# A change to a kernel

A Trainium2 kernel in Tile for eight cores. Each change is traced through the code before it is run; then its result is given, and at the end why.

## The inputs

From the reference program:

~~~python
D_MODEL = 1024
BATCH = 1
SEQ = 256
DEPTH = 2
CTX_LEN = 256
GRID_W = 64
N_MIXERS = 2
N_HEADS = 8
HEAD_DIM = 64
V_DIM = 2 * HEAD_DIM
QK_WIDTH = N_HEADS * 2 * HEAD_DIM
V_WIDTH = N_HEADS * V_DIM
ROPE_THETA = 10000.0
ROPE_PAIRS = HEAD_DIM // 4
N_FOURIER_GROUPS = 4
FOURIER_GROUP = D_MODEL // N_FOURIER_GROUPS
D_FF = 2816
N_MOD = 9
Q_BLOCK = 128
EPS = 1e-6
N_ATTN_LAYERS = (DEPTH + N_MIXERS - 1) // N_MIXERS
N_FOURIER_LAYERS = DEPTH // N_MIXERS
kernel_name = "hybrid_diffattn_fnet_macaron_dit_block"
_drawn_inputs = setup_float32
def setup_float32(seed: int = 0) -> dict:
    key = jax.random.key(0)
    ks = jax.random.split(key, 24)
    nrm = jax.random.normal
    f32 = jnp.float32
    NA, NF = N_ATTN_LAYERS, N_FOURIER_LAYERS
    return {
        "x": nrm(ks[0], (BATCH, SEQ, D_MODEL), f32),
        "c": nrm(ks[1], (BATCH, D_MODEL), f32),
        "ctx": nrm(ks[2], (BATCH, CTX_LEN, D_MODEL), f32),
        "c_ctx": nrm(ks[3], (D_MODEL,), f32),
        "norm_g": 1.0 + 0.05 * nrm(ks[4], (DEPTH, 3, D_MODEL), f32),
        "w_mod": 0.5 * nrm(ks[5], (DEPTH, D_MODEL, N_MOD * D_MODEL), f32) * D_MODEL ** -0.5,
        "b_mod": 0.01 * nrm(ks[6], (DEPTH, N_MOD * D_MODEL), f32),
        "ffn1_w_gu": nrm(ks[7], (DEPTH, D_MODEL, 2 * D_FF), f32) * D_MODEL ** -0.5,
        "ffn1_w_d": nrm(ks[8], (DEPTH, D_FF, D_MODEL), f32) * D_FF ** -0.5,
        "ffn2_w_gu": nrm(ks[9], (DEPTH, D_MODEL, 2 * D_FF), f32) * D_MODEL ** -0.5,
        "ffn2_w_d": nrm(ks[10], (DEPTH, D_FF, D_MODEL), f32) * D_FF ** -0.5,
        "attn_w_qkv": nrm(ks[11], (NA, D_MODEL, 2 * QK_WIDTH + V_WIDTH), f32) * D_MODEL ** -0.5,
        "attn_w_o": nrm(ks[12], (NA, V_WIDTH, D_MODEL), f32) * V_WIDTH ** -0.5,
        "attn_q_g": 1.0 + 0.05 * nrm(ks[13], (NA, HEAD_DIM), f32),
        "attn_k_g": 1.0 + 0.05 * nrm(ks[14], (NA, HEAD_DIM), f32),
        "attn_lam_q1": 0.1 * nrm(ks[15], (NA, HEAD_DIM), f32),
        "attn_lam_k1": 0.1 * nrm(ks[16], (NA, HEAD_DIM), f32),
        "attn_lam_q2": 0.1 * nrm(ks[17], (NA, HEAD_DIM), f32),
        "attn_lam_k2": 0.1 * nrm(ks[18], (NA, HEAD_DIM), f32),
        "attn_sub_g": 1.0 + 0.05 * nrm(ks[19], (NA, V_DIM), f32),
        "fourier_w": nrm(ks[20], (NF, D_MODEL, D_MODEL), f32) * D_MODEL ** -0.5,
    }
def setup_float32(seed=0):
    import zlib
    import numpy as np
    out = dict(_drawn_inputs(seed))
    spreads = {}
    factors = {'norm_g': 2.694,
     'b_mod': 3.318,
     'attn_q_g': 8.0,
     'attn_k_g': 8.0,
     'attn_lam_q1': 6.559,
     'attn_lam_k1': 8.0,
     'attn_lam_q2': 6.974,
     'attn_lam_k2': 8.0,
     'attn_sub_g': 4.837}
    for name, (base, spread) in spreads.items():
        noise = np.random.default_rng([zlib.crc32(name.encode()), seed]).standard_normal(out[name].shape)
        drawn = base * np.exp(spread * noise) if base else spread * noise
        out[name] = __import__('jax').numpy.asarray(drawn.astype(out[name].dtype))
    for name, factor in factors.items():
        out[name] = (out[name] * factor).astype(out[name].dtype)
    return out
def setup_inputs():
    return {k: jnp.asarray(v).astype(jnp.bfloat16) for k, v in setup_float32(0).items()}
~~~

## The kernel

This version passes the check below. Parts that the changes do not touch are left out, as marked.

~~~python
import math
import numpy as np
import ml_dtypes
import concourse.bass as bass
from concourse import mybir
A8 = ("core_a", "core_b", "hbm")
ALU = mybir.AluOpType
AF = mybir.ActivationFunctionType
AX = mybir.AxisListType
F32, F16, BF, I32 = mybir.dt.float32, mybir.dt.float16, mybir.dt.bfloat16, mybir.dt.int32
GRP = [list(range(8))]
FF = 352
MT = ((0, 128), (128, 128), (256, 96))
def input_shard_spec():
    return {
        "c": (None, A8),
        "c_ctx": (A8,),
        "w_mod": (None, A8, None),
        "ffn1_w_d": (None, A8, None),
        "ffn2_w_d": (None, A8, None),
        "attn_w_o": (None, A8, None),
        "fourier_w": (None, None, A8),
    }
def _consts():
    n = np.arange(256)
    ang = 2 * np.pi * np.outer(n, n) / 256
    C = (np.cos(ang) / 16).reshape(2, 128, 256).transpose(1, 0, 2).reshape(128, 512)
    S = (np.sin(ang) / 16).reshape(2, 128, 256).transpose(1, 0, 2).reshape(128, 512)
# ... lines 29 to 37 left out
    cols = np.tile(np.arange(64, dtype=np.float32), 4)
# ... lines 39 to 41 left out
    ct = np.zeros((128, 256), np.float32)
    st = np.zeros((128, 256), np.float32)
    for p in range(128):
        ax, hh, i = (p // 32) % 2, (p // 16) % 2, p % 16
        ct[p] = cos[:, ax, i]
        st[p] = sin[:, ax, i] * (-1.0 if hh == 0 else 1.0)
    kf = np.concatenate([ct, st], axis=1).astype(np.float32)
    return k16, kbf, kf
def kernel(tc, ins, outs):
    nc = tc.nc
    V, S, P, T, Y = nc.vector, nc.scalar, nc.gpsimd, nc.tensor, nc.sync
    ET = mybir.EngineType
    NOSYNC = mybir.DependencyInfo(mybir.DependencyClass.NoSync, mybir.DependencyReason.DATA)
    SYNC = mybir.DependencyInfo(mybir.DependencyClass.Sync, mybir.DependencyReason.DATA)
# ... lines 56 to 58 left out
    with tc.sbuf_pool(name="sb", bufs=1) as sb, tc.sbuf_pool(name="wk", bufs=2) as wk, tc.psum_pool(name="ps", bufs=1) as ps, tc.manual_schedule(engines={ET.PE, ET.Activation, ET.DVE, ET.SP, ET.Pool}):
        def bank(tag, bufs, dt=F32):
            return ps.tile([128, 512] if dt == F32 else [128, 1024], dt, tag=tag, bufs=bufs, name=tag)
        def gu_bank(dt=F32):
            return bank("gu", 3, dt)
        def dn_bank(dt=F32):
            return bank("dn", 3, dt)
        def sm_bank(dt=F32):
            return bank("sm", 2, dt)
        MW = {"m0": 32, "m1": 64, "m2": 24, "m3": 72}
        order = "m0 m1 p0 p1 h0 p0 h1 p1 h0 h1 m2 p0 p1 h0 h1 m3 p0 h0 p1 h1 p0 h0 s0 p1 h1 s1 f h0 h1 q0 q1 o0 o1".split()
        loads = []
        last = {}
        paced = [0]
        def ld(out, in_, after=None):
            i = Y.dma_start(out=out, in_=in_)
            if paced[0]:
                tc.add_manual_dep(i.ins, loads[-paced[0]].ins.name, SYNC, reason="pace")
            if after is not None:
                tc.add_manual_dep(i.ins, after.ins.name, SYNC, reason="pace")
            loads.append(i)
            return i
        craw = sb.tile([128, 2], BF, name="craw")
        doh = nc.inline_tensor(np.repeat(np.eye(8, dtype=np.float32), 128, axis=0), name="doh")
        dsel = nc.inline_tensor(np.tile(np.eye(16), (8, 1)).astype(np.float16), name="dsel")
        wm0 = sb.tile([128, 9216], BF, tag="wm", name="wm0")
        k16 = sb.tile([128, 1792], F16, name="k16s")
        kbf = sb.tile([128, 512], BF, name="kbfs")
        kfl = sb.tile([128, 512], F32, name="kfls")
        id16, perm16 = k16[:, 0:128], k16[:, 128:256]
        idbf, blk64, on1024, on128 = kbf[:, 0:128], kbf[:, 128:256], kbf[:, 256:384], kbf[:, 384:512]
        xt = [wk.tile([128, 1024], BF, tag="rv", bufs=4, name=f"xt{g}") for g in range(4)]
        xo = sb.tile([64, 1024], BF, name="xo")
        bm = sb.tile([72, 2, 128], BF, name="bm")
        ng = sb.tile([48, 128], BF, name="ng")
        tok = [ins["ctx"][0][0:128, :], ins["ctx"][0][128:256, :], ins["x"][0][0:128, :], ins["x"][0][128:256, :]]
        wgu, wd = {}, {}
        def ld_gu(l, f, parts=1):
            w = sb.tile([128, 8, 2, FF], BF, name=f"wgu{l}{f}")
            wgu[l, f] = w
            n = 8 // parts
            out = []
            for j in range(2):
                src = ins[f"ffn{f}_w_gu"][l][:, bass.ds(pid * FF + j * 2816, FF)].rearrange("(k p) f -> p k f", p=128)
                for q in range(parts):
                    out.append(lambda o=w[:, q * n:(q + 1) * n, j, :], s=src[:, q * n:(q + 1) * n, :], **kw: ld(o, s, **kw))
            return out
        def ld_d(l, f, **kw):
            w = sb.tile([128, 3, 1024], BF, name=f"wd{l}{f}")
            ld(w[:, 0:2, :], ins[f"ffn{f}_w_d"][l][0:256, :].rearrange("(k p) f -> p k f", p=128), **kw)
            ld(w[0:96, 2, :], ins[f"ffn{f}_w_d"][l][256:352, :])
            wd[l, f] = w
        S.dma_start(out=craw[:, 0:1], in_=ins["c"][0].rearrange("(p o) -> p o", o=1))
        S.dma_start(out=craw[:, 1:2], in_=ins["c_ctx"].rearrange("(p o) -> p o", o=1))
# ... lines 113 to 121 left out
        eps = sb.tile([128, 1], F32, name="eps")
        V.memset(eps[:], 1e-6)
        mhalf = sb.tile([128, 1], F32, name="mhalf")
        V.memset(mhalf[:], -0.5)
        epsr = sb.tile([1, 128], F32, name="epsr")
        V.memset(epsr[:], 1e-6)
        ones1 = sb.tile([1, 128], F32, name="ones1")
        V.memset(ones1[:], 1.0)
        wz = sb.tile([128, 128], F16, name="wz")
        V.memset(wz[:], 0.0)
        def warm(n, tile=None):
            tile = sm_bank() if tile is None else tile
            for _ in range(n):
                T.matmul(tile[:, 0:128], lhsT=wz[:], rhs=wz[:], start=True, stop=True)
        def rsqrt(out, v, w, name):
            t = wk.tile([128, w], F32, tag=f"rs_t{w}", name=name + "t")
            u = wk.tile([128, w], F32, tag=f"rs_u{w}", name=name + "u")
# ... lines 139 to 150 left out
            V.scalar_tensor_tensor(out, u[:], 1.5, out, ALU.add, ALU.mult)
        def run(*gens):
            gens = list(gens)
            while gens:
                for g in list(gens):
                    if next(g, StopIteration) is StopIteration:
                        gens.remove(g)
        def late(g, n):
            for _ in range(n):
                yield
            yield from g
        opened = []
        def out_tile(kind):
            c = kind[0]
            if c == "p":
                return wk.tile([128, 8, 128], F16, tag="rv", bufs=4, name="rv")
            if c == "h":
                return wk.tile([128, 8, 8, 16], F16, tag="hall", bufs=4, name="hall")
            if c == "m":
                return sb.tile([128, 8, MW[kind]], F32, name="mr" + kind)
            if c == "s":
                return wk.tile([128, 1], F32, tag="rft", name="rft")
            if c == "q":
                return wk.tile([128, 1024], F16, tag="rv", bufs=4, name="rq")
            if c == "f":
                return sb.tile([128, 8, 2, 16], F16, name="fr")
            return wk.tile([128, 1024], BF, tag="xr", name="oall")
        def view(kind, t):
            if kind[0] == "h":
                return t[:].rearrange("p r a t -> p r (a t)")
            if kind[0] == "f":
                return t[:].rearrange("p a h t -> p a (h t)")
            return t[:]
        def open_next():
            if not order or opened:
                return
            kind = order.pop(0)
            t = out_tile(kind)
            o = view(kind, t)
            cm = tc.collective(replica_groups=GRP, shared_outs=[o], sems=1, stream=kind)
            opened.append((kind, t, o, cm, cm.__enter__()))
        def exchange(kind, in_):
            open_next()
            k2, t, o, cm, cc = opened.pop()
            assert k2 == kind, (k2, kind)
            c = kind[0]
            pat = dict(rearrange="R p S f -> S p R f") if c in "pf" else dict(rearrange="R (S t) f -> S (R t) f") if c == "q" else dict(repeat="R p f -> S (R p) f" if c in "os" else "R p f -> S p R f")
            inc = cc.remote_dma_broadcast_einops(o, in_, remote_sem=cc.sems[0], **pat)
            cc.wait_inc(cc.sems[0], inc, acquire=[o])
            cm.__exit__(None, None, None)
            open_next()
            return t
        wms = [wm0]
        cs = sb.tile([128, 2], F16, name="cs")
        S.activation(cs[:], craw[:], AF.Silu)
        cop = {}
        cz = sb.tile([128, 32], F16, name="cz")
        P.memset(cz[:], 0.0)
        S.copy(cz[:, 0:1], cs[:, 0:1])
        def mods_partial(l, b0, b1, nv, name, stream):
            n = b1 - b0
            pm = sm_bank()
            for b in range(b0, b1):
                T.matmul(pm[:, (b - b0) * nv:(b - b0 + 1) * nv], lhsT=wms[l][:, b * 128:(b + 1) * 128], rhs=cs[:, 0:nv], start=True, stop=True)
            mine = sb.tile([128, n * nv], F32, name=name + "p")
            cop[name] = V.tensor_copy(mine[:], pm[:, 0:n * nv])
            return exchange(stream, mine[:])
        def mods_tail(l, n, n1):
            pm = gu_bank()
            mine = sb.tile([128, n], F32, name="m1p")
            for b in range(n):
                T.matmul(pm[:, b:b + 32], lhsT=wms[l][:, b * 128:(b + 1) * 128], rhs=cz[:], start=True, stop=True)
                if b == n1:
                    yield
            yield
            V.tensor_copy(mine[:], pm[:, 0:n])
            yield exchange("m3", mine[:])
        bt = sb.tile([128, 2, 72], F32, name="bt")
        gt = sb.tile([128, 2, 3, 8], F32, name="gt")
        md = {(0, 0): sb.tile([128, 9, 8], F32, name="md00"), (0, 1): sb.tile([128, 9, 8], F32, name="md01"), (1, 0): sb.tile([128, 9, 8], F32, name="md10")}
        md16 = {}
        coef = {}
        def mods_finish(l, every, b0, b1, nv):
            n = b1 - b0
            tot = sb.tile([128, n * nv], F32, name=f"mt{l}{b0}")
            last["tot"] = V.tensor_reduce(tot[:], every[:].rearrange("p r f -> p f r"), AX.X, ALU.add)
            for v in reversed(range(nv)):
                V.tensor_tensor(md[l, v][:].rearrange("p k a -> p (k a)")[:, b0:b1], tot[:].rearrange("p (n v) -> p n v", v=nv)[:, :, v], bt[:, l, b0:b1], ALU.add)
        def mod_ab(l, v, j):
            a = sb.tile([128, 8], F32, name=f"ca{l}{v}{j}")
            V.scalar_tensor_tensor(a[:], md[l, v][:, 3 * j + 1, :], 1.0, gt[:, l, j, :], ALU.add, ALU.mult)
            coef[l, v, j] = (a, md[l, v][:, 3 * j, :])
        def mod_b16(l, j, vs):
            W = 32 if len(vs) == 1 else 2
            t = sb.tile([128, 8, W], F16, name=f"sh{l}{j}")
            if W > 2:
                P.memset(t[:], 0.0)
            for i, v in enumerate(vs):
                V.tensor_scalar(t[:, :, i], md[l, v][:, 3 * j, :], 16.0 if (l, j) == (1, 1) else 1.0, None, ALU.mult)
            md16[l, j] = t
        def mod_gate(l, v, j):
            if j == 1:
                coef[l, v, "g", j] = md[l, v][:, 5, :]
            else:
                g = sb.tile([128, 8], F32, name=f"cg{l}{v}{j}")
                V.tensor_scalar(g[:], md[l, v][:, 3 * j + 2, :], 8.0 if (l, j) == (0, 0) else 0.5, None, ALU.mult)
                coef[l, v, "g", j] = g[:]
        ss = [sb.tile([128, 1], F32, name=f"ss{g}") for g in range(4)]
        r0 = [sb.tile([128, 1], F32, name=f"r0{g}") for g in range(4)]
        xT = {}
        def stat(g, eng):
            junk = wk.tile([128, 1024], F16, tag="junk", name="junk")
            if eng is S:
                S.activation(junk[:], xt[g][:], AF.Square, scale=1 / 32, accum_out=ss[g][:])
            else:
                V.scalar_tensor_tensor(junk[:], xt[g][:], 1 / 1024, xt[g][:], ALU.mult, ALU.mult, accum_out=ss[g][:])
            if g == 0:
                V.tensor_scalar(ss[g][:], ss[g][:], 1e-6, None, ALU.add)
                run(rsqrt(r0[g][:], ss[g][:], 1, "r0n"))
            else:
                P.tensor_scalar(ss[g][:], ss[g][:], 1e-6, None, ALU.add)
                P.tensor_tensor(r0[g][:], ss[g][:], mhalf[:], ALU.pow)
        def xnorm_v(g):
            xr = wk.tile([128, 1024], F16, tag="xr", name="xr")
            V.tensor_scalar(xr[:], xt[g][:], r0[g][:], None, ALU.mult)
            return xr
        xrs = {}
        def xnorm(g, split=False):
            xr = xrs.pop(g) if g in xrs else xnorm_v(g)
            pxs = [dn_bank(F16), dn_bank(F16)] if split else [dn_bank(F16)] * 2
            for a in range(8):
                T.transpose(pxs[a // 4][:, a * 128:(a + 1) * 128], xr[:, a * 128:(a + 1) * 128], id16)
            xT[g] = pxs
        h0 = [wk.tile([128, 8, 8, 16], F16, tag="hall", bufs=4, name=f"h0{g}").rearrange("p r a t -> p (r a t)").rearrange("p (a q) -> p a q", a=8) for g in range(4)]
        def h0_evac(g, eng):
            a_, b_ = coef[0, 1 if g < 2 else 0, 0]
            for a in KO:
                src = xT[g][a // 4][:, a * 128:(a + 1) * 128]
                if eng is V or (eng is None and a < 4):
                    V.tensor_scalar(h0[g][:, a, :], src, a_[:, a:a + 1], b_[:, a:a + 1], ALU.mult, ALU.add)
                else:
                    S.activation(h0[g][:, a, :], src, AF.Identity, bias=b_[:, a:a + 1], scale=a_[:, a:a + 1])
        KO = (0, 4, 1, 5, 2, 6, 3, 7)
# ... lines 294 to 315 left out
        wq = sb.tile([128, 8, 3, 128], BF, name="wq")
# ... lines 317 to 329 left out
        qkg = sb.tile([128, 2], BF, name="qkg")
        sg = sb.tile([128, 1], BF, name="sg")
        lamv = sb.tile([1, 4, 64], BF, name="lamv")
        wo = sb.tile([128, 1024], BF, name="wo")
        gu11, gu12 = [], []
        def late_loads(after):
            Y.dma_start(out=sel[:], in_=dsel[:, :])
            Y.dma_start(out=oh[:], in_=doh[bass.ds(pid * 128, 128), :])
            paced[0] = 3
            for k, i in enumerate(ld_gu(0, 2, 2)):
                i(**(dict(after=after) if k == 0 else {}))
            wm1 = sb.tile([128, 9216], BF, tag="wm", name="wm1")
            wms.append(wm1)
            for j in range(6):
                ld(wm1[:, j * 1536:(j + 1) * 1536], ins["w_mod"][1][:, j * 1536:(j + 1) * 1536])
            ld(k16[:, 256:1792], d16[:, 256:1792])
            ld(wf[:], ins["fourier_w"][0].rearrange("(g k p) f -> p g k f", g=4, p=128))
            ld_d(0, 2)
            gu11.extend(ld_gu(1, 1, 2))
            paced[0] = 2
        def loads_3():
            gu11[0](after=last["sl"])
            gu11[1]()
            gu11[2]()
            gu11[3]()
            ld_d(1, 1)
            gu12.extend(ld_gu(1, 2, 2))
        def loads_4():
            gu12[0](after=last["sl"])
            paced[0] = 3
            gu12[1]()
            gu12[2]()
            gu12[3]()
        def loads_5():
            ld_d(1, 2, after=last["sl"])
        wf = sb.tile([128, 4, 2, 128], BF, name="wf")
        oh = sb.tile([128, 8], F32, name="oh")
        sel = sb.tile([128, 16], F16, name="sel")
        own5 = sb.tile([128, 1], F32, name="own5")
# ... lines 369 to 376 left out
        def tick(n=1):
            for _ in range(n):
                if bg and next(bg[0], StopIteration) is StopIteration:
                    bg.pop(0)
        def flush():
            while bg:
                tick()
        def gu_mm(mi, rhs, l, f, mid=None):
            m0, mw = MT[mi]
            pg = gu_bank()
            for j in range(2):
                for i, k in enumerate(KO):
                    T.matmul(pg[0:mw, j * 128:(j + 1) * 128], lhsT=wgu[l, f][:, k, j, m0:m0 + mw], rhs=rhs(k), start=(i == 0), stop=(i == 7))
                if j == 0 and mid is not None:
                    mid()
            return pg
        def gu_vec(act, mi, pg, bias=None):
            mw = MT[mi][1]
            sl = wk.tile([128, 128], F32, tag="sl", bufs=3, name="sl")
            if bias is None:
                S.activation(sl[0:mw, :], pg[0:mw, 0:128], AF.Silu)
                V.scalar_tensor_tensor(act[0:mw, mi, :], pg[0:mw, 128:256], 0.0625, sl[0:mw, :], ALU.mult, ALU.mult)
            else:
                last["sl"] = S.activation(sl[0:mw, :], pg[0:mw, 0:128], AF.Silu, bias=bias[0:mw, mi:mi + 1])
                V.scalar_tensor_tensor(act[0:mw, mi, :], pg[0:mw, 128:256], bias[0:mw, 3 + mi:4 + mi], sl[0:mw, :], ALU.add, ALU.mult)
        def ffn_gu(rhs, l, f, between=()):
            act = wk.tile([128, 3, 128], F16, tag="act", bufs=3, name="act")
            between = list(between)
            for mi in range(3):
                gu_vec(act, mi, gu_mm(mi, rhs, l, f))
                if between:
                    b = between.pop(0)
                    if b is not None:
                        b()
            return act
        def ffn_bias2(l, f, j, mk):
            pm = mk()
            for jj in range(2):
                for mi, (m0, mw) in enumerate(MT):
                    c = jj * 3 + mi
                    for k in range(8):
                        T.matmul(pm[0:mw, c * 32:c * 32 + 32], lhsT=wgu[l, f][:, k, jj, m0:m0 + mw], rhs=md16[l, j][:, k, :], start=(k == 0), stop=(k == 7))
            yield
            t = sb.tile([128, 6], F32, name=f"gb{l}{f}")
            for c0, c1, mw in ((0, 2, 128), (2, 3, 96), (3, 5, 128), (5, 6, 96)):
                V.tensor_scalar(t[0:mw, c0:c1], pm[0:mw, c0 * 32:c1 * 32:32], 1.0, None, ALU.mult)
            yield t
        def ffn_bias(l, f, j, mk):
            b = ffn_bias2(l, f, j, mk)
            next(b)
            return next(b)
        def down(act, w, kts, gate, stream, mid=None, mk=None):
            part = wk.tile([128, 8, 8, 16], F16, tag="part", bufs=3, name="part")
            pds = [(mk or dn_bank)(), (mk or dn_bank)()]
            n = len(kts)
            early = [(h, i) for h in range(2) for i in range(n - 1)]
# ... lines 433 to 439 left out
            for a in range(4):
                S.activation(part[:, :, a, :], pds[0][:, a * 128:(a + 1) * 128].rearrange("p (s t) -> p s t", s=8), AF.Identity, scale=gate[:, a:a + 1])
            V.tensor_tensor(part[:].rearrange("p s a t -> p a s t")[:, 4:8], pds[1][:].rearrange("p (a s t) -> p a s t", a=4, s=8), gate[:, 4:8, None, None].to_broadcast([128, 4, 8, 16]), ALU.mult)
            return exchange("p" + stream, part[:].rearrange("p s a t -> p s (a t)"))
        def ffn_down(act, l, f, gate, stream, mid=None):
            return down(lambda mi, mw: act[0:mw, mi, :], lambda mi, mw, a: wd[l, f][0:mw, mi, a * 128:(a + 1) * 128], [(i, m[1]) for i, m in enumerate(MT)], gate, stream, mid)
        def resid_sum(rv, xr):
            psu = sm_bank()
            for r in range(8):
                T.matmul(psu[:, 0:128], lhsT=id16, rhs=rv[:, r, :], start=(r == 0), stop=(r == 7))
            return V.tensor_tensor(xr[:].rearrange("p a t -> p (a t)"), xr[:].rearrange("p a t -> p (a t)"), psu[:, 0:128], ALU.add)
        st = ("0", "1")
        acts = [None] * 4
        hA = [None] * 4
        def normA(g):
            a_, b_ = coef[0, 1 if g < 2 else 0, 1]
            resid_sum(rvs[g], xres[g])
            sq = wk.tile([128, 8, 16], BF, tag="sq", bufs=3, name="sq")
            S.activation(sq[:], xres[g][:], AF.Square)
            xa = wk.tile([128, 8, 16], F32, tag="xaf", name="xaf")
            V.tensor_tensor(xa[:], xres[g][:], a_[:, :, None].to_broadcast([128, 8, 16]), ALU.mult)
            yield
            pm = sm_bank()
            for a in range(8):
                T.matmul(pm[:, 0:16], lhsT=on1024, rhs=sq[:, a, :], start=(a == 0), stop=(a == 7))
            rr = wk.tile([128, 16], F32, tag="rr", bufs=3, name="rr")
            S.activation(rr[:], pm[:, 0:16], AF.Ln, bias=eps[:])
            S.activation(rr[:], rr[:], AF.Exp, scale=-0.5)
            V.tensor_tensor(xa[:], xa[:], rr[:, None, :].to_broadcast([128, 8, 16]), ALU.mult)
            xs = wk.tile([128, 8, 16], F16, tag="xa", bufs=3, name="xs")
            last["xs"] = V.tensor_tensor(xs[:], xa[:], b_[:, :, None].to_broadcast([128, 8, 16]), ALU.add)
            hA[g] = exchange("h" + st[g % 2], xs[:].rearrange("p a t -> p (a t)"))
        rvs = [None] * 4
        xres = []
        def own_rows():
            po = sm_bank(BF)
            for a in range(8):
                T.transpose(po[:, a * 64:(a + 1) * 64], xo[:, a * 128:(a + 1) * 128], idbf[0:64, 0:64])
            for g in range(4):
                t = sb.tile([128, 8, 16], F32, name=f"xres{g}")
                V.tensor_copy(t[:], po[:, 0:512].rearrange("p (a q) -> p a q", a=8)[:, :, g * 16:(g + 1) * 16])
                xres.append(t)
        mm = {}
        def m01_send():
            mm["01"] = mods_partial(0, 16, 48, 2, "m01", "m1")
        gf = sb.tile([128, 2, 2], F32, name="gf")
        qkg16 = sb.tile([128, 2], F16, name="qkg16")
        def qk_gains():
            V.tensor_copy(qkg16[:], qkg[:])
            pgx = sm_bank()
            T.matmul(pgx[:, 0:2], lhsT=id16, rhs=qkg16[:], start=True, stop=True)
            T.matmul(pgx[:, 2:4], lhsT=perm16, rhs=qkg16[:], start=True, stop=True)
            V.tensor_copy(gf[:].rearrange("p s j -> p (s j)"), pgx[:, 0:4])
            V.tensor_scalar(gf[:, :, 0], gf[:, :, 0], 0.125, None, ALU.mult)
        lp = sb.tile([1, 2, 64], F32, name="lp")
        ls = sb.tile([1, 2], F32, name="ls")
        le = sb.tile([1, 2], F32, name="le")
        nl = sb.tile([1, 1], F32, name="nl")
        sgs = sb.tile([128, 1], F32, name="sgs")
        def lam_1():
            V.tensor_tensor(lp[:], lamv[:, 0::2, :], lamv[:, 1::2, :], ALU.mult)
            V.tensor_reduce(ls[:], lp[:], AX.X, ALU.add)
            V.tensor_scalar(sgs[:], sg[:], 0.8, None, ALU.mult)
        stat(2, S)
        acts[0] = ffn_gu(lambda k: h0[0][:, k, :], 0, 1, between=(None, lambda: xrs.update({2: xnorm_v(2)})))
        stat(3, S)
        acts[1] = ffn_gu(lambda k: h0[1][:, k, :], 0, 1, between=(lambda: (xnorm(2), h0_evac(2, V)), lambda: (m01_send(), loads_2(cop["m01"]), xrs.update({3: xnorm_v(3)})), lambda: xnorm(3)))
        acts[2] = ffn_gu(lambda k: h0[2][:, k, :], 0, 1, between=(lambda: h0_evac(3, V), None, own_rows))
        mods_finish(0, mm["01"], 16, 48, 2)
        for v in (1, 0):
            mod_gate(0, v, 0)
            mod_ab(0, v, 1)
        mod_gate(0, 0, 1)
        rvs[0] = ffn_down(acts[0], 0, 1, coef[0, 1, "g", 0], st[0])
        acts[3] = ffn_gu(lambda k: h0[3][:, k, :], 0, 1, between=(qk_gains, lam_1))
        S.preload_act_table_set("natural_log_exp_and_others")
        S.activation(le[:], ls[:], AF.Exp)
        ctab = sb.tile([128, 2, 2, 256], F32, name="ctab")
        for s in range(2):
            for j in range(2):
                V.tensor_scalar(ctab[:, s, j, :], kfl[:, s * 256:(s + 1) * 256], gf[:, s, j:j + 1], None, ALU.mult)
        rvs[1] = ffn_down(acts[1], 0, 1, coef[0, 1, "g", 0], st[1])
        V.scalar_tensor_tensor(nl[:], le[:, 1:2], -0.2, le[:, 0:1], ALU.add, ALU.subtract)
        na = [normA(g) for g in range(4)]
        next(na[0])
        rvs[2] = ffn_down(acts[2], 0, 1, coef[0, 0, "g", 0], st[0], lambda: run(na[0]))
        next(na[1])
        rvs[3] = ffn_down(acts[3], 0, 1, coef[0, 0, "g", 0], st[1], lambda: run(na[1]))
        gb = {}
        qk = sb.tile([128, 2, 256], F16, name="qk")
        kc = sb.tile([128, 256], F16, name="kc")
        vtok = sb.tile([128, 4, 128], F16, name="vtok")
        def proj(g):
            pk = dn_bank()
            js = (1, 2) if g < 2 else (0, 1, 2)
            for j in js:
                for k in range(8):
                    T.matmul(pk[:, j * 128:(j + 1) * 128], lhsT=wq[:, k, j, :], rhs=hA[g][:, :, k, :], start=(k == 0), stop=(k == 7))
            return pk
        def qkv(g, pk):
            n0 = 1 if g < 2 else 0
            nn = 2 - n0
            t0 = (g % 2) * 128
            W = nn * 128
            r16 = wk.tile([128, 2, 128], F16, tag="r16", name="r16")
            sq = wk.tile([128, 2, 128], BF, tag="hsq", name="hsq")
            S.activation(sq[:, n0:2, :], pk[:, n0 * 128:256].rearrange("p (j t) -> p j t", t=128), AF.Square)
            V.tensor_copy(r16[:, n0:2, :], pk[:, n0 * 128:256].rearrange("p (j t) -> p j t", t=128))
            vT = wk.tile([128, 128], F16, tag="vT", name="vT")
            S.copy(vT[:], pk[:, 256:384])
            yield
            if g >= 2:
                psw = gu_bank()
                T.matmul(psw[:, 0:256], lhsT=perm16, rhs=r16[:].rearrange("p j t -> p (j t)"), start=True, stop=True)
            pm = sm_bank()
            T.matmul(pm[:, 0:W], lhsT=blk64, rhs=sq[:, n0:2, :].rearrange("p j t -> p (j t)"), start=True, stop=True)
            yield
            r = wk.tile([128, 2, 128], F32, tag="hr", name="hr")
            rf = r[:, n0:2, :].rearrange("p j t -> p (j t)")
            S.activation(rf, pm[:, 0:W], AF.Ln, bias=eps[:])
            S.activation(rf, rf, AF.Exp, scale=-0.5)
            if g >= 2:
                warm(12)
                m1 = wk.tile([128, 2, 128], F32, tag="m1", name="m1")
                m2 = wk.tile([128, 2, 128], F32, tag="m2", name="m2")
                V.tensor_tensor(m1[:], r16[:], ctab[:, 0, :, t0:t0 + 128], ALU.mult)
                V.tensor_tensor(m2[:], psw[:, 0:256].rearrange("p (j t) -> p j t", j=2), ctab[:, 1, :, t0:t0 + 128], ALU.mult)
                V.tensor_tensor(m1[:], m1[:], m2[:], ALU.add)
                V.tensor_tensor(qk[:, :, t0:t0 + 128], m1[:], r[:], ALU.mult)
            else:
                V.scalar_tensor_tensor(kc[:, t0:t0 + 128], r16[:, 1, :], gf[:, 0, 1:2], r[:, 1, :], ALU.mult, ALU.mult)
            yield
            pv = sm_bank(F16)
            T.transpose(pv[:, 0:128], vT[:], id16)
            S.copy(vtok[:, g, :], pv[:, 0:128])
        pq = sb.tile([128, 8, 2, 128], F16, name="pq")
        def fold(s, mk):
            pps = []
            for mt in range(2):
                pp = mk()
                pps.append(pp)
                for kt in range(2):
                    o = 256 + s * 512 + kt * 256 + mt * 128
                    T.matmul(pp[:].rearrange("p (g f) -> p g f", g=4), lhsT=k16[:, o:o + 128], rhs=wf[:, :, kt, :], start=(kt == 0), stop=(kt == 1))
            yield
            V.tensor_copy(pq[:, 0::2, s, :], pps[0][:].rearrange("p (g f) -> p g f", g=4))
            S.copy(pq[:, 1::2, s, :], pps[1][:].rearrange("p (g f) -> p g f", g=4))
        pks = [proj(0)]
        next(na[2])
        run(na[2])
        pks.append(proj(1))
        next(na[3])
        run(na[3])
        late_loads(last["xs"])
        pks.append(proj(2))
        m02 = mods_partial(0, 48, 72, 1, "m02", "m2")
        q0, q1, q2 = [qkv(g, pks[g]) for g in range(3)]
        next(q0)
        next(q1)
        run(q0, q1)
        next(q2)
        next(q2)
        pks.append(proj(3))
        run(q2, late(qkv(3, pks[3]), 0))
        mods_finish(0, m02, 48, 72, 1)
        mod_ab(0, 0, 2)
        mod_gate(0, 0, 2)
        mod_b16(0, 2, (0,))
        pnl = sm_bank()
        T.matmul(pnl[:, 0:1], lhsT=ones1[:], rhs=nl[:], start=True, stop=True)
        nlam = sb.tile([128, 1], F32, name="nlam")
        V.tensor_copy(nlam[:], pnl[:, 0:1])
        es, dg = {}, {}
        def scores(qb, c):
            pS = dn_bank() if (qb, c) == (1, 1) else gu_bank()
            q_ = qk[c * 64:(c + 1) * 64, 0, qb * 128:(qb + 1) * 128]
            T.matmul(pS[:, 0:256], lhsT=q_, rhs=kc[c * 64:(c + 1) * 64, :], start=True, stop=True)
            T.matmul(pS[:, 256:512], lhsT=q_, rhs=qk[c * 64:(c + 1) * 64, 1, :], start=True, stop=True)
            nm = wk.tile([128, 1], F32, tag="nm", bufs=4, name="nm")
            V.tensor_reduce(nm[:], pS[:], AX.X, ALU.max, negate=True)
            yield
            e = wk.tile([128, 512], F16, tag="e", bufs=4, name="e")
            z = wk.tile([128, 1], F32, tag="z", bufs=4, name="z")
            S.activation(e[:], pS[:], AF.Exp, bias=nm[:], accum_out=z[:])
            yield
            yield
            r = wk.tile([128, 1], F32, tag="rz", bufs=4, name="rz")
            V.reciprocal(r[:], z[:])
            d = wk.tile([128, 128], F16, tag="dg", bufs=4, name="dg")
            if c == 0:
                V.tensor_scalar(d[:], id16, r[:], None, ALU.mult)
            else:
                V.tensor_scalar(d[:], id16, r[:], nlam[:], ALU.mult, ALU.mult)
            es[qb, c], dg[qb, c] = e, d
        on, pTs, aTs, pOs, ros = {}, {}, {}, {}, {}
        def att_t(qb):
            pT = [sm_bank(), sm_bank()] if qb == 0 else [dn_bank(), dn_bank()]
            for c in range(2):
                for kb in range(4):
                    T.matmul(pT[kb // 2][:, (kb % 2) * 128:(kb % 2 + 1) * 128], lhsT=es[qb, c][:, kb * 128:(kb + 1) * 128], rhs=dg[qb, c][:], start=(c == 0 and kb % 2 == 0), stop=(c == 1 and kb % 2 == 1))
            aT = wk.tile([128, 512], F16, tag="aT", name="aT")
            S.copy(aT[:, 0:256], pT[0][:, 0:256])
            V.tensor_copy(aT[:, 256:512], pT[1][:, 0:256])
            aTs[qb] = aT
        def att_pv(qb):
            pO = gu_bank()
            for kb in range(4):
                T.matmul(pO[:, 0:128], lhsT=vtok[:, kb, :], rhs=aTs[qb][:, kb * 128:(kb + 1) * 128], start=(kb == 0), stop=(kb == 3))
            osq = wk.tile([128, 128], BF, tag="osq", name="osq")
            S.activation(osq[:], pO[:, 0:128], AF.Square)
            pOs[qb] = pO, osq
        def att_rms(qb):
            pm = sm_bank()
            T.matmul(pm[:, 0:128], lhsT=on128, rhs=pOs[qb][1][:], start=True, stop=True)
            ro = wk.tile([128, 128], F32, tag="ro", name="ro")
            S.activation(ro[:], pm[:, 0:128], AF.Ln, bias=eps[:])
            S.activation(ro[:], ro[:], AF.Exp, scale=-0.5)
            t = wk.tile([128, 128], F16, tag="on", name="on")
            V.scalar_tensor_tensor(t[:], pOs[qb][0][:, 0:128], sgs[:], ro[:], ALU.mult, ALU.mult)
            on[qb] = t
        def att_out(qb, mk):
            rvs[2 + qb] = down(lambda mi, mw: on[qb][:], lambda mi, mw, a: wo[:, a * 128:(a + 1) * 128], [(0, 128)], coef[0, 0, "g", 1], st[qb], mk=mk)
        run(scores(0, 0), late(scores(0, 1), 0), late(scores(1, 0), 1), late(scores(1, 1), 1))
        gb[0, 2] = ffn_bias(0, 2, 2, dn_bank)
        warm(6, gu_bank())
        att_t(0)
        att_t(1)
# ... lines 667 to 669 left out
        att_rms(1)
        warm(10, gu_bank())
        att_out(0, dn_bank)
        att_out(1, gu_bank)
        S.preload_act_table(AF.Silu)
        m1g = mods_tail(1, 72, 48)
        next(m1g)
        run(fold(0, sm_bank))
        def none():
            pass
        RC = 0.4464307894023197
        def rms_mm(pm, sq):
            T.matmul(pm, lhsT=epsr[:], rhs=ones1[:, 0:16], start=True, stop=False)
            for a in range(8):
                T.matmul(pm, lhsT=on1024, rhs=sq[:, a, :], start=False, stop=(a == 7))
        def rsqrt2(out, v, w):
            t = wk.tile([128, w], F32, tag=f"rs_t{w}", name="rt_")[0:out.shape[0], :]
            V.tensor_scalar(out.bitcast(I32), v.bitcast(I32), -0.5, 1596981248.0, ALU.mult, ALU.add)
            yield
            V.tensor_tensor(t, out, out, ALU.mult)
            yield
            V.tensor_tensor(t, t, v, ALU.mult)
            yield
            V.scalar_tensor_tensor(t, t, -3.1110840511271336, t, ALU.add, ALU.mult)
            yield
            V.scalar_tensor_tensor(out, t, 4.351175813981286, out, ALU.add, ALU.mult)
            yield
        rF = {}
        def normf(g):
            resid_sum(rvs[g], xres[g])
            xs = wk.tile([128, 8, 16], F16, tag="xa", bufs=3, name="xs")
            V.tensor_tensor(xs[:], xres[g][:], coef[1, 0, 1][0][:, :, None].to_broadcast([128, 8, 16]), ALU.mult)
            hA[g] = exchange("h" + st[g % 2], xs[:].rearrange("p a t -> p (a t)"))
            sq = wk.tile([128, 8, 16], BF, tag="sq", bufs=3, name="sq")
            S.activation(sq[:], xres[g][:], AF.Square)
            yield
            pm = sm_bank()
            T.matmul(pm[0:16, 0:1], lhsT=epsr[:, 0:16], rhs=ones1[:, 0:1], start=True, stop=False)
            for a in range(8):
                T.matmul(pm[0:16, 0:1], lhsT=sq[:, a, :], rhs=on1024[:, 0:1], start=False, stop=(a == 7))
            yield
            rr = wk.tile([128, 1], F32, tag="rrf", name="rrf")
            yield from rsqrt2(rr[0:16, :], pm[0:16, 0:1], 1)
            rF[g] = exchange("s" + st[g % 2], rr[0:16, :])
        def norm(g, j, l):
            resid_sum(rvs[g], xres[g])
            sq = wk.tile([128, 8, 16], BF, tag="sq", bufs=3, name="sq")
            S.activation(sq[:], xres[g][:], AF.Square)
            xa = wk.tile([128, 8, 16], F32, tag="xaf", name="xaf")
            V.tensor_tensor(xa[:], xres[g][:], coef[l, 0, j][0][:, :, None].to_broadcast([128, 8, 16]), ALU.mult)
            yield
            pm = sm_bank()
            rms_mm(pm[:, 0:16], sq)
            yield
            rr = wk.tile([128, 16], F32, tag="rr", bufs=3, name="rr")
            yield from rsqrt2(rr[:], pm[:, 0:16], 16)
            xs = wk.tile([128, 8, 16], F16, tag="xa", bufs=3, name="xs")
            add = (l, j) == (1, 0)
            V.scalar_tensor_tensor(xa[:] if add else xs[:], xa[:], RC, rr[:, None, :].to_broadcast([128, 8, 16]), ALU.mult, ALU.mult)
            if add:
                V.tensor_tensor(xs[:], xa[:], coef[l, 0, j][1][:, :, None].to_broadcast([128, 8, 16]), ALU.add)
            hA[g] = exchange("h" + st[g % 2], xs[:].rearrange("p a t -> p (a t)"))
        def steps(g, n=99):
            for _ in range(n):
                if next(g, StopIteration) is StopIteration:
                    break
        def ffn_layer(l, f, gate, bias, gen3=None, gen2=None, a0=none, a2=none, amid=none, b0=none, b2=none, post=none, dn=None, late2=False):
            act = [wk.tile([128, 3, 128], F16, tag="act", bufs=3, name="act") for _ in range(2)]
            def tile_of(i, mi, mid=None, end=none):
                h = hA[2 + i]
                pg = gu_mm(mi, lambda k: h[:, :, k, :], l, f, mid)
                end()
                gu_vec(act[i], mi, pg, bias)
            e3, e2 = gen3 or iter(()), gen2 or iter(())
            dn = dn or ffn_down
# ... lines 745 to 762 left out
        wdg = sb.tile([128, 3, 1024], F16, name="wdg")
        gbc = []
        g16 = sb.tile([128, 8], F16, name="g16")
        def gate_rows():
            V.tensor_copy(g16[:], coef[1, 0, "g", 2])
            gbc.append(wk.tile([128, 1024], F16, tag="part", bufs=3, name="gbc"))
            for h in range(2):
                pg = gu_bank()
                for q in range(4):
                    a = h * 4 + q
                    T.matmul(pg[:, q * 128:(q + 1) * 128], lhsT=g16[:, a:a + 1].to_broadcast([128, 128]), rhs=id16, start=(q == 0), stop=(q == 3))
                S.copy(gbc[0][:, h * 512:(h + 1) * 512], pg[:])
        def gate_fold(k):
            mw = MT[k][1]
            V.tensor_tensor(wdg[0:mw, k, :], wd[1, 2][0:mw, k, :], gbc[0][0:mw, :], ALU.mult)
        def down_tok(act, l, f, gate, stream, mid=None):
            part = wk.tile([128, 1024], F16, tag="part", bufs=3, name="part")
            pds = [dn_bank(), dn_bank()]
            for h, mi in ((0, 0), (0, 1), (1, 0), (1, 1), (0, 2), (1, 2)):
                mw = MT[mi][1]
                T.matmul(pds[h][:], lhsT=act[0:mw, mi, :], rhs=wdg[0:mw, mi, h * 512:(h + 1) * 512], start=(mi == 0), stop=(mi == 2))
            V.tensor_copy(part[:, 0:512], pds[0][:])
            S.copy(part[:, 512:1024], pds[1][:])
            return exchange("q" + stream, part[:])
        xhl = [sb.tile([128, 2, 8, 16], BF, name=f"xhl{i}") for i in range(2)]
        def x_split(i):
            V.tensor_copy(xhl[i][:, 0], xres[2 + i][:])
            V.tensor_tensor(xhl[i][:, 1], xres[2 + i][:], xhl[i][:, 0], ALU.subtract)
        def x_tok(i):
            ps_ = [sm_bank(), sm_bank()] if i == 0 else [gu_bank(), gu_bank()]
            for h in range(2):
                for q in range(4):
                    for s in range(2):
                        T.matmul(ps_[h][0:16, q * 128:(q + 1) * 128], lhsT=xhl[i][:, s, h * 4 + q, :], rhs=idbf, start=(q == 0 and s == 0), stop=False)
            return ps_
        psx = {}
        stores = []
        def final(i):
            for h in range(2):
                T.matmul(psx[i][h][0:16, :], lhsT=sel[:], rhs=rvs[2 + i][:, h * 512:(h + 1) * 512], start=False, stop=True)
            ot = wk.tile([16, 1024], BF, tag="junk", name="ot")
            lc = V.tensor_copy(ot[:, 0:512], psx[i][0][0:16, :])
            S.copy(ot[:, 512:1024], psx[i][1][0:16, :])
            oall = exchange("o" + st[i], ot[:])
            stores.append(oall)
            if i == 1:
                for k, t in enumerate(stores):
                    o = Y.dma_start(out=outs[0][0][k * 128:(k + 1) * 128, :], in_=t[:])
                    if k == 0:
                        tc.add_manual_dep(o.ins, lc.ins.name, SYNC, reason="after the last partials")
        e2 = norm(2, 2, 0)
        steps(e2, 1)
        next(m1g)
        steps(e2, 1)
        e3 = norm(3, 2, 0)
        steps(e2)
        warm(12, gu_bank())
        steps(e3, 1)
        warm(6, gu_bank())
        steps(e3)
        mm["1"] = next(m1g)
        gb[1, 1] = sb.tile([128, 6], F32, name="gb11")
        P.memset(gb[1, 1][:], 0.0)
        def mods1_fin():
            mods_finish(1, mm["1"], 0, 72, 1)
            mod_ab(1, 0, 0)
        def mods1_rest():
            warm(12, gu_bank())
            mod_gate(1, 0, 0)
            for j in (1, 2):
                mod_ab(1, 0, j)
                mod_gate(1, 0, j)
                mod_b16(1, j, (0,))
            oj = sb.tile([128, 8], F32, name="oj")
            V.tensor_tensor(oj[:], oh[:], coef[1, 0, "g", 1], ALU.mult)
            V.tensor_reduce(own5[:], oj[:], AX.X, ALU.add)
        ffn_layer(0, 2, coef[0, 0, "g", 2], gb[0, 2], gen2=norm(2, 0, 1), a0=loads_3, b0=mods1_fin, post=mods1_rest, late2=True)
        ffn_layer(1, 1, coef[1, 0, "g", 0], gb[1, 1], gen3=norm(3, 0, 1), gen2=normf(2), a0=loads_4, a2=lambda: run(fold(1, gu_bank)), b0=loads_5)
        pf = dn_bank()
        def four_proj(g):
            hc = wk.tile([128, 8, 128], F16, tag="xr", name="hc")
            hv = hA[g][:].rearrange("p r a t -> p a r t")
            V.tensor_copy(hc[:, 0:6, :].rearrange("p a (r t) -> p a r t", r=8), hv[:, 0:6])
            S.copy(hc[:, 6:8, :].rearrange("p a (r t) -> p a r t", r=8), hv[:, 6:8])
            ph = dn_bank()
            for n_, k in enumerate((0, 1, 6, 2, 3, 7, 4, 5)):
                T.matmul(ph[:, 0:256], lhsT=hc[:, k, :], rhs=pq[:, k, :, :].rearrange("p s f -> p (s f)"), start=(n_ == 0), stop=(n_ == 7))
            return ph
        def four_tok(g, ph):
            i = g - 2
            t = wk.tile([128, 256], F16, tag="hp", name="hp")
            V.tensor_scalar(t[:], ph[:, 0:256], rF[g][:], RC, ALU.mult, ALU.mult)
            for s in range(2):
                o = 256 + (0 if s == 0 else 1024) + i * 256
                T.matmul(pf[:, 0:256], lhsT=t[:, s * 128:(s + 1) * 128], rhs=k16[:, o:o + 256], start=(i == 0 and s == 0), stop=(i == 1 and s == 1))
            if i == 0:
                for k in range(8):
                    T.matmul(pf[:, 0:1], lhsT=pq[:, k, 0, :], rhs=md16[1, 1][:, k, 0:1], start=False, stop=False)
        e3 = normf(3)
        warm(16, gu_bank())
        ph = four_proj(2)
        steps(e3, 2)
        four_tok(2, ph)
        steps(e3)
        warm(10, gu_bank())
        ph = four_proj(3)
        gate_rows()
        four_tok(3, ph)
        fo = sb.tile([128, 8, 2, 16], F16, name="fo")
# ... lines 872 to 877 left out
        pm = gu_bank()
        rr = wk.tile([128, 32], F32, tag="rr2", name="rr2")
        xaf, xsq = [], []
        for g in (2, 3):
            V.tensor_tensor(xres[g][:], xres[g][:], fr[:, :, g - 2, :], ALU.add)
            sq = wk.tile([128, 8, 16], BF, tag="sq", bufs=3, name="sq")
# ... lines 884 to 886 left out
        for g in (2, 3):
            for a in range(8):
                T.matmul(pm[:, (g - 2) * 16:(g - 1) * 16], lhsT=on1024, rhs=xsq[g - 2][:, a, :], start=False, stop=(a == 7 and g == 3))
            xa = wk.tile([128, 8, 16], F32, tag="xaf", name="xaf")
# ... lines 891 to 896 left out
        for g in (2, 3):
            xs = wk.tile([128, 8, 16], F16, tag="xa", bufs=3, name="xs")
            V.scalar_tensor_tensor(xs[:], xaf[g - 2][:], RC, rr[:, None, (g - 2) * 16:(g - 1) * 16].to_broadcast([128, 8, 16]), ALU.mult, ALU.mult)
            hA[g] = exchange("h" + st[g % 2], xs[:].rearrange("p a t -> p (a t)"))
        gb[1, 2] = next(gb12)
# ... lines 902 to 909 left out
~~~

## The check

Each version is built for the chip and then run in the instruction-level simulator with its race detector on. The run must end, and the outputs must be finite and agree with the reference within bounds. A version can fail by a data race, a semaphore race, a deadlock, NaN or inf, wrong values, a read of memory that it has not written, or a refusal by the build. The simulator fills memory that was never written with NaN and refuses most reads of bytes that still belong to an earlier tile. Tile gives a tile its slot at its first write; tiles of one tag take their slots in the order in which the code first writes them, while other ready work may be reordered; a deadlock over slots is found when the kernel is built. The race detector takes semaphore waits and drains, with what follows from them, as order. Queue order serves between TensorE's matmuls and transposes, except in the row-tile case below; on another engine it does not order a compute instruction's write after an earlier compute instruction's read, whatever the distance. It also counts as data races, when nothing orders them, two engines on one PSUM bank and 32-partition quadrant, reads included; two matmuls from different row tiles of one tiling mode into one bank and quadrant; and two Pool instructions in which different Q7 cores both read or both write the same 16 partitions, the cores being counted from each operand's start partition. A wait on an engine's compute instruction covers its earlier compute instructions. Most reads of SBUF or PSUM bytes last written under another tensor's name are refused, padding included.

## Change 1, to the kernel above

~~~diff
--- before.py
+++ after.py
@@ -66,7 +66,7 @@
         def sm_bank(dt=F32):
             return bank("sm", 2, dt)
         MW = {"m0": 32, "m1": 64, "m2": 24, "m3": 72}
-        order = "m0 m1 p0 p1 h0 p0 h1 p1 h0 h1 m2 p0 p1 h0 h1 m3 p0 h0 p1 h1 p0 h0 s0 p1 h1 s1 f h0 h1 q0 q1 o0 o1".split()
+        order = "m0 m1 p0 p1 m2 h0 h1 p0 p1 h0 h1 p0 p1 h0 h1 m3 p0 h0 p1 h1 p0 h0 s0 p1 h1 s1 f h0 h1 q0 q1 o0 o1".split()
         loads = []
         last = {}
         paced = [0]
@@ -451,6 +451,23 @@
         st = ("0", "1")
         acts = [None] * 4
         hA = [None] * 4
+        RC = 0.4464307894023197
+        def rms_mm(pm, sq):
+            T.matmul(pm, lhsT=epsr[:], rhs=ones1[:, 0:16], start=True, stop=False)
+            for a in range(8):
+                T.matmul(pm, lhsT=on1024, rhs=sq[:, a, :], start=False, stop=(a == 7))
+        def rsqrt2(out, v, w):
+            t = wk.tile([128, w], F32, tag=f"rs_t{w}", name="rt_")[0:out.shape[0], :]
+            V.tensor_scalar(out.bitcast(I32), v.bitcast(I32), -0.5, 1596981248.0, ALU.mult, ALU.add)
+            yield
+            V.tensor_tensor(t, out, out, ALU.mult)
+            yield
+            V.tensor_tensor(t, t, v, ALU.mult)
+            yield
+            V.scalar_tensor_tensor(t, t, -3.1110840511271336, t, ALU.add, ALU.mult)
+            yield
+            V.scalar_tensor_tensor(out, t, 4.351175813981286, out, ALU.add, ALU.mult)
+            yield
         def normA(g):
             a_, b_ = coef[0, 1 if g < 2 else 0, 1]
             resid_sum(rvs[g], xres[g])
@@ -460,12 +477,17 @@
             V.tensor_tensor(xa[:], xres[g][:], a_[:, :, None].to_broadcast([128, 8, 16]), ALU.mult)
             yield
             pm = sm_bank()
-            for a in range(8):
-                T.matmul(pm[:, 0:16], lhsT=on1024, rhs=sq[:, a, :], start=(a == 0), stop=(a == 7))
             rr = wk.tile([128, 16], F32, tag="rr", bufs=3, name="rr")
-            S.activation(rr[:], pm[:, 0:16], AF.Ln, bias=eps[:])
-            S.activation(rr[:], rr[:], AF.Exp, scale=-0.5)
-            V.tensor_tensor(xa[:], xa[:], rr[:, None, :].to_broadcast([128, 8, 16]), ALU.mult)
+            if g < 2:
+                rms_mm(pm[:, 0:16], sq)
+                yield from rsqrt2(rr[:], pm[:, 0:16], 16)
+                V.scalar_tensor_tensor(xa[:], xa[:], RC, rr[:, None, :].to_broadcast([128, 8, 16]), ALU.mult, ALU.mult)
+            else:
+                for a in range(8):
+                    T.matmul(pm[:, 0:16], lhsT=on1024, rhs=sq[:, a, :], start=(a == 0), stop=(a == 7))
+                S.activation(rr[:], pm[:, 0:16], AF.Ln, bias=eps[:])
+                S.activation(rr[:], rr[:], AF.Exp, scale=-0.5)
+                V.tensor_tensor(xa[:], xa[:], rr[:, None, :].to_broadcast([128, 8, 16]), ALU.mult)
             xs = wk.tile([128, 8, 16], F16, tag="xa", bufs=3, name="xs")
             last["xs"] = V.tensor_tensor(xs[:], xa[:], b_[:, :, None].to_broadcast([128, 8, 16]), ALU.add)
             hA[g] = exchange("h" + st[g % 2], xs[:].rearrange("p a t -> p (a t)"))
@@ -510,22 +532,21 @@
             mod_gate(0, v, 0)
             mod_ab(0, v, 1)
         mod_gate(0, 0, 1)
+        na = [normA(g) for g in range(4)]
+        gb = {}
         rvs[0] = ffn_down(acts[0], 0, 1, coef[0, 1, "g", 0], st[0])
-        acts[3] = ffn_gu(lambda k: h0[3][:, k, :], 0, 1, between=(qk_gains, lam_1))
+        rvs[1] = ffn_down(acts[1], 0, 1, coef[0, 1, "g", 0], st[1])
+        acts[3] = ffn_gu(lambda k: h0[3][:, k, :], 0, 1, between=(lambda: mm.update({"02": mods_partial(0, 48, 72, 1, "m02", "m2")}), lambda: (next(na[0]), qk_gains()), lambda: (run(na[0]), lam_1())))
+        next(na[1])
         S.preload_act_table_set("natural_log_exp_and_others")
         S.activation(le[:], ls[:], AF.Exp)
+        rvs[2] = ffn_down(acts[2], 0, 1, coef[0, 0, "g", 0], st[0], lambda: run(na[1]))
+        rvs[3] = ffn_down(acts[3], 0, 1, coef[0, 0, "g", 0], st[1])
         ctab = sb.tile([128, 2, 2, 256], F32, name="ctab")
         for s in range(2):
             for j in range(2):
                 V.tensor_scalar(ctab[:, s, j, :], kfl[:, s * 256:(s + 1) * 256], gf[:, s, j:j + 1], None, ALU.mult)
-        rvs[1] = ffn_down(acts[1], 0, 1, coef[0, 1, "g", 0], st[1])
         V.scalar_tensor_tensor(nl[:], le[:, 1:2], -0.2, le[:, 0:1], ALU.add, ALU.subtract)
-        na = [normA(g) for g in range(4)]
-        next(na[0])
-        rvs[2] = ffn_down(acts[2], 0, 1, coef[0, 0, "g", 0], st[0], lambda: run(na[0]))
-        next(na[1])
-        rvs[3] = ffn_down(acts[3], 0, 1, coef[0, 0, "g", 0], st[1], lambda: run(na[1]))
-        gb = {}
         qk = sb.tile([128, 2, 256], F16, name="qk")
         kc = sb.tile([128, 256], F16, name="kc")
         vtok = sb.tile([128, 4, 128], F16, name="vtok")
@@ -559,7 +580,8 @@
             S.activation(rf, pm[:, 0:W], AF.Ln, bias=eps[:])
             S.activation(rf, rf, AF.Exp, scale=-0.5)
             if g >= 2:
-                warm(12)
+                if g == 3:
+                    warm(8)
                 m1 = wk.tile([128, 2, 128], F32, tag="m1", name="m1")
                 m2 = wk.tile([128, 2, 128], F32, tag="m2", name="m2")
                 V.tensor_tensor(m1[:], r16[:], ctab[:, 0, :, t0:t0 + 128], ALU.mult)
@@ -591,20 +613,25 @@
         next(na[3])
         run(na[3])
         late_loads(last["xs"])
+        q0, q1 = [qkv(g, pks[g]) for g in range(2)]
+        next(q0)
+        next(q1)
         pks.append(proj(2))
-        m02 = mods_partial(0, 48, 72, 1, "m02", "m2")
-        q0, q1, q2 = [qkv(g, pks[g]) for g in range(3)]
+        q2 = qkv(2, pks[2])
+        next(q2)
         next(q0)
         next(q1)
         run(q0, q1)
         next(q2)
+        pks.append(proj(3))
         next(q2)
-        pks.append(proj(3))
-        run(q2, late(qkv(3, pks[3]), 0))
-        mods_finish(0, m02, 48, 72, 1)
+        q3 = qkv(3, pks[3])
+        next(q3)
+        mods_finish(0, mm["02"], 48, 72, 1)
         mod_ab(0, 0, 2)
         mod_gate(0, 0, 2)
         mod_b16(0, 2, (0,))
+        run(q3, q2)
         pnl = sm_bank()
         T.matmul(pnl[:, 0:1], lhsT=ones1[:], rhs=nl[:], start=True, stop=True)
         nlam = sb.tile([128, 1], F32, name="nlam")
@@ -674,26 +701,8 @@
         S.preload_act_table(AF.Silu)
         m1g = mods_tail(1, 72, 48)
         next(m1g)
-        run(fold(0, sm_bank))
         def none():
             pass
-        RC = 0.4464307894023197
-        def rms_mm(pm, sq):
-            T.matmul(pm, lhsT=epsr[:], rhs=ones1[:, 0:16], start=True, stop=False)
-            for a in range(8):
-                T.matmul(pm, lhsT=on1024, rhs=sq[:, a, :], start=False, stop=(a == 7))
-        def rsqrt2(out, v, w):
-            t = wk.tile([128, w], F32, tag=f"rs_t{w}", name="rt_")[0:out.shape[0], :]
-            V.tensor_scalar(out.bitcast(I32), v.bitcast(I32), -0.5, 1596981248.0, ALU.mult, ALU.add)
-            yield
-            V.tensor_tensor(t, out, out, ALU.mult)
-            yield
-            V.tensor_tensor(t, t, v, ALU.mult)
-            yield
-            V.scalar_tensor_tensor(t, t, -3.1110840511271336, t, ALU.add, ALU.mult)
-            yield
-            V.scalar_tensor_tensor(out, t, 4.351175813981286, out, ALU.add, ALU.mult)
-            yield
         rF = {}
         def normf(g):
             resid_sum(rvs[g], xres[g])
@@ -816,10 +825,12 @@
         steps(e2, 1)
         e3 = norm(3, 2, 0)
         steps(e2)
-        warm(12, gu_bank())
+        f0 = fold(0, dn_bank)
+        next(f0)
         steps(e3, 1)
         warm(6, gu_bank())
         steps(e3)
+        run(f0)
         mm["1"] = next(m1g)
         gb[1, 1] = sb.tile([128, 6], F32, name="gb11")
         P.memset(gb[1, 1][:], 0.0)
~~~

### Trace

1. The hunks in order.
   - `order`: the list of collective kinds is permuted, with m2 moved up behind the first p0 p1.
   - `RC`, `rms_mm`, `rsqrt2`: moved above `normA`; tag rs_t16, tile `epsr`.
   - `normA`: for g < 2 the Ln/Exp pair is replaced by `rms_mm` plus `rsqrt2`; one sm bank, tags rr and xaf.
   - FFN1 tail: `rvs[1]` now precedes `acts[3]`; m2, `na[0]`, `qk_gains` and `lam_1` sit in its `between`; `na[1]` is the mid of `rvs[2]`; `gb` and `na` move up; `ctab` moves down.
   - `qkv`: `warm(12)` for g >= 2 becomes `warm(8)` for g == 3; sm bank.
   - qkv driver: the four generators are interleaved anew; tags r16, hsq, vT, hr, banks dn, sm, gu.
   - `fold(0, sm_bank)` becomes `fold(0, dn_bank)`, opened between `norm(2)` and `norm(3)` and finished after them; two dn banks, `pq`.

2. Collective order. `exchange` asserts `k2 == kind`, so does the call sequence match the list? The calls are m0 (its site is left out), m1 in `m01_send`, p0 and p1 from `rvs[0]` and `rvs[1]`. Inside `acts[3]` comes m2 after mi=0, and h0 after mi=2 when `run(na[0])` ends. `run(na[1])` in the mid of `rvs[2]` gives h1, provided that the left-out lines of `down` call mid before its `exchange`. Then p0, p1, then h0 and h1 from na[2] and na[3], p0 and p1 from `att_out`, h0 and h1 from the two `norm` generators, and m3. The new list reads m0 m1 p0 p1 m2 h0 h1 p0 p1 h0 h1 p0 p1 h0 h1 m3. They agree.

3. Slots for the receive tiles. Tag rv has 4 slots, first held by xt0 to xt3; the four `rvs` take them in turn, and each xt was consumed by `xnorm_v` before. The attention p0 opens when hA[3]'s exchange exits, on the slot of `rvs[0]`, which `resid_sum` of `normA(0)` has read. Tag hall has 4 slots held by h0[0..3]; the first h0 opens after m2, when `acts[0]` is already issued, and hA[3] takes the slot of h0[3] after `acts[3]`. No later reader blocks an earlier opening.

4. `normA` for g < 2. Does `rms_mm` read something unwritten? `epsr` and `ones1` are memset near the top, under those names. `rsqrt2` takes `v` = `pm[:, 0:16]`, one PSUM input viewed as I32, and `t` under rs_t16 at width 16. The product with `RC` is the form that `norm` uses, followed by the add of `b_`. `coef[0, v, 1]` is set by `mod_ab(0, v, 1)` before `rvs[0]`, and `own_rows` fills `xres` during `acts[2]`. The values agree with the former rsqrt up to its polynomial error.

5. m2 early. `mods_partial(0, 48, 72, 1, ...)` reads `wm0` columns 6144 to 9215. Of the `w_mod` tiles `late_loads` writes only `wm1`, so the load of those columns stands in left-out lines which the old order also ran before. With `wm1` on the single slot of tag wm, the last read of `wm0` now precedes `late_loads` in the code, which lightens that wait.

6. `act` has bufs=3 and there are four acts. `acts[3]` takes the slot of `acts[0]`, read by `rvs[0]`'s matmuls, which are issued earlier. The dn bank: `rvs[0]` and `rvs[1]` need four tiles of three slots, and each is evacuated by its own `down` before the next one's needs. `lam_1` writes `ls` before `le`; `qk_gains` writes `gf` before `ctab`. These close.

7. qkv driver, by hand. `wk` is opened with `bufs=2`, and `r16`, `hsq`, `vT`, `hr` name no `bufs`, so each tag has two slots. Segment 1 of `qkv` ends at its first `yield`, after `S.activation(sq...)`, `V.tensor_copy(r16[:, n0:2, :], ...)` and `S.copy(vT[:], pk[:, 256:384])`. Segment 2 is the `blk64` matmul into an sm bank. Segment 3 holds Ln, Exp and, for g < 2, `V.scalar_tensor_tensor(kc..., r16[:, 1, :], ...)`. Segment 4 is `T.transpose(pv[:, 0:128], vT[:], id16)`.
   - `next(q0)`: r16 slot 0, vT slot 0, hsq slot 0.
   - `next(q1)`: r16 slot 1, vT slot 1, hsq slot 1.
   - `pks.append(proj(2))`, `q2 = qkv(2, pks[2])`, `next(q2)`: a third r16, a third vT, a third hsq.
   - only then the unchanged `next(q0)`, `next(q1)`, `run(q0, q1)`, which run segments 2, then 3 and 4.

8. Is any of the first two r16 tiles released by the time q2 writes the third? q0's r16 is last read by the `kc` instruction in q0's segment 3, and q1's likewise. Both are VectorE instructions, issued after q2's `V.tensor_copy(r16...)`, also on VectorE. The kernel runs under `tc.manual_schedule(engines={ET.PE, ET.Activation, ET.DVE, ET.SP, ET.Pool})`, so VectorE's stream follows the code, and the Trainium skill states that VectorE's queue is strict FIFO. The write waits for a slot that only a later instruction of the same queue frees. That is a cycle with one engine in it.

9. The same for vT, as a second test. q2's `S.copy(vT[:], ...)` waits for q0's transpose on TensorE. That transpose writes `pv` on an sm bank; sm has two, held by q0's and q1's `pm` from segment 2. `pm` of q0 is freed by `S.activation(rf, pm[:, 0:W], AF.Ln, ...)`, which stands behind the blocked `S.copy` on ScalarE. A second cycle closes, ScalarE to TensorE to ScalarE. hsq alone would be harmless, since q0's and q1's `sq` are read by TensorE in segment 2, which waits for no ScalarE work behind the third write.

10. Did the former order avoid this? There `run(q0, q1)` finished both generators before the first `next(q2)`, and q2 and q3 then held two tiles of each tag. So the two slots sufficed exactly, and the new `next(q2)` in front of segment 2 makes three live. Could reordering rescue it? Only if `kc` of q0 passed q2's copy on VectorE, which a hand-ordered engine does not allow. The case of `wm1` in the old code, written ahead of the last read of `wm0`, differs: writer on SP, reader on TensorE, no loop.

11. The rest. q3's segment 1 comes after q0 and q1 are done, so r16 holds q2 and q3 only. `run(q3, q2)`: q3's `psw` (gu) and `pm` (sm), then q2's `pv` (sm), two sm at most at a time; `warm(8)` then takes an sm slot whose earlier tile is read by instructions already issued. `fold` on dn holds two of three banks while `norm(3)` uses only sm, and its evacuation comes before the next `down`. `pq` for s=0 is written before `four_proj`.

12. Weighing. Only the driver of step 7 fails: a third r16 and a third vT on two slots, with the releasing reads behind the blocked writes in the same queues. It does not depend on timing, and a slot cycle is found when the kernel is built, ahead of any data effect. The forecast is a deadlock.

Verdict before the run: it deadlocks (chance of passing: 5 in 100).

### Result

The version deadlocked.

~~~text
concourse.bass_interp.DeadlockException: Deadlock detected!
Tile sm_1176 (needed by I-1177, InstMatmult from kernel.py::595) is waiting for a slot of tag 'sm' (without tag= or offset=, a tile's tag is its name) of pool 'ps' (bufs=2); all of that tag's slots are held by sm_1164, sm_1166.
Tile r16_1158 (needed by I-1161, InstTensorCopy from kernel.py::568) is waiting for a slot of tag 'r16' (without tag= or offset=, a tile's tag is its name) of pool 'wk' (bufs=2); all of that tag's slots are held by r16_1121, r16_1127.
If the tiles on a line above must be live at the same time, raise bufs= for their tag or give some of them another tag.
Core 0, ins I-1163, InstTensorCopy from kernel.py::570 deadlocked waiting for instruction I-1161, InstTensorCopy from kernel.py::568 to complete in instruction I-1163
Core 0, ins I-1169, InstActivation from kernel.py::580 deadlocked waiting for instruction I-1163, InstTensorCopy from kernel.py::570 to start in instruction I-1169
Core 0, ins I-1170, InstActivation from kernel.py::581 deadlocked waiting for instruction I-1169, InstActivation from kernel.py::580 to complete in instruction I-1170
Core 0, ins I-1171, InstTensorScalarPtr from kernel.py::592 deadlocked waiting for instruction I-1170, InstActivation from kernel.py::581 to complete in instruction I-1171
Core 0, ins I-1171, InstTensorScalarPtr from kernel.py::592 deadlocked waiting for instruction I-1161, InstTensorCopy from kernel.py::568 to start in instruction I-1171
Core 0, ins I-1173, InstActivation from kernel.py::580 deadlocked waiting for instruction I-1169, InstActivation from kernel.py::580 to start in instruction I-1173
Core 0, ins I-1173, InstActivation from kernel.py::580 deadlocked waiting for instruction I-1170, InstActivation from kernel.py::581 to start in instruction I-1173
Core 0, ins I-1174, InstActivation from kernel.py::581 deadlocked waiting for instruction I-1173, InstActivation from kernel.py::580 to complete in instruction I-1174
[cut]
~~~

## Trying a fix

Steps 7 to 9 found it: `r16_1158` is q2's tile, `r16_1121` and `r16_1127` are those of q0 and q1, and `sm_1176` is step 9's `pv`. A third slot for both `r16` and `vT` keeps the new interleaving; the printed message is cut.

~~~diff
--- before.py
+++ after.py
@@ -563,9 +563,9 @@
             t0 = (g % 2) * 128
             W = nn * 128
-            r16 = wk.tile([128, 2, 128], F16, tag="r16", name="r16")
+            r16 = wk.tile([128, 2, 128], F16, tag="r16", bufs=3, name="r16")
             sq = wk.tile([128, 2, 128], BF, tag="hsq", name="hsq")
             S.activation(sq[:, n0:2, :], pk[:, n0 * 128:256].rearrange("p (j t) -> p j t", t=128), AF.Square)
             V.tensor_copy(r16[:, n0:2, :], pk[:, n0 * 128:256].rearrange("p (j t) -> p j t", t=128))
-            vT = wk.tile([128, 128], F16, tag="vT", name="vT")
+            vT = wk.tile([128, 128], F16, tag="vT", bufs=3, name="vT")
             S.copy(vT[:], pk[:, 256:384])
             yield
~~~

With three slots, q2's first segment waits for no later VectorE or ScalarE read, and q3's reuses tiles that q0 and q1 have finished. `hsq` stays at two, because its releasing `blk64` matmul waits for nothing behind the third write. The cost is 512 plus 256 bytes per partition, which likely fits. Left-out loads, the moved m2 exchange or a race that the deadlock hid remain the risk; the counts printed here close, so passing is likely. Chance of passing: 83 in 100.

The patched version passed the check.

The pass confirms that three slots for `r16` and `vT` clear the deadlock, and that `hsq` holds with two. It does not test either raise alone, and the patched version was not run on a chip. The patch cures the fault for the check, adds no order and keeps the whole interleaving; it gives up 768 bytes per partition, which the try only guessed would fit beside left-out tiles. The printed code offers another place to mend, which was not run: moving q2's first `next(q2)` behind `run(q0, q1)`, as before the change, at the price of that part of the interleaving.

## Why change 1 failed

The rule that decides is the slot count: a tag without its own `bufs` takes the pool's, here 2 for `wk`, and a third tile's first write must wait until the last use of an earlier tile. On a hand-ordered engine that use cannot pass a write that stands ahead of it. Before the change, `run(q0, q1)` finished both generators before the first `next(q2)`, so two slots were enough.

On a chip. The build stops while the instructions are being ordered, so no program exists and nothing reaches a chip.

The trace in hindsight. The forecast was right, by the true cause. Step 8 decided it. Step 12 says "the releasing reads behind the blocked writes in the same queues"; that holds for `r16`, but `vT` is released by `T.transpose` on TensorE, while its writer is `S.copy` on ScalarE. Step 9's second cycle through `vT` was not run alone: the message lists no waiting `vT` tile, and I-1163 waits for I-1161, a wait the trace missed. The patched version gives `vT` three slots together with `r16`. The held sm banks of step 9 are confirmed, and so is its remark that `hsq` alone is harmless, since the patched version passed with two slots for it. Step 8's reading of `tc.manual_schedule` as fixed order was an assumption, which the message settles. Steps 2 and 5 leaned on left-out lines.

To carry over. When generators on hand-ordered engines are interleaved anew, count for each pool tag the tiles written before the first one's last reader is issued, and compare that with `bufs`, the pool's default included. A larger count deadlocks only where that last reader waits, through its own queue or through other engines, for something behind the blocked write: `hsq` also had three such tiles on two slots and was harmless.
